# A change to a kernel

A Trainium2 kernel in Tile. Each change is traced through the code before it is run; then its result is given, and at the end why.

## The inputs

From the reference program:

~~~python
D_MODEL = 1024
BATCH = 1
SEQ = 512
DEPTH = 1
HG_HEADS = 4
HG_HD = 128
HG_WIDTH = HG_HEADS * HG_HD
HG_CHUNK = 64
NSA_HEADS = 8
NSA_KV_HEADS = 2
NSA_HD = 64
NSA_GROUP = NSA_HEADS // NSA_KV_HEADS
NSA_WIDTH = NSA_HEADS * NSA_HD
NSA_KV_WIDTH = NSA_KV_HEADS * NSA_HD
N_BRANCH = 3
CMP_BLOCK = 32
CMP_STRIDE = 16
CMP_HIDDEN = 256
SLC_BLOCK = 64
SLC_TOPK = 16
SLC_Q_CHUNK = 64
WIN = 512
WIN_Q_BLOCK = 128
MIX_WIDTH = HG_WIDTH + NSA_WIDTH
ROPE_DIM = NSA_HD // 4
ROPE_THETA = 500000.0
D_FF = 2816
CONV_W = 3
EPS = 1e-6
NEG = -1e30
IN_SIZES = [HG_WIDTH] * 4 + [NSA_WIDTH] + [NSA_KV_WIDTH] * 6 + [N_BRANCH * NSA_HEADS]
IN_COLS = sum(IN_SIZES)
kernel_name = "hymba_hgrn2_nsa_convffn_adaln"
_drawn_inputs = setup_inputs
def setup_inputs(seed: int = 0) -> dict:
    key = jax.random.key(seed)
    ks = jax.random.split(key, 24)
    f32 = jnp.float32
    def nrm(k, shape, s):
        return jax.random.normal(k, shape, f32) * s
    return {
        "x": nrm(ks[0], (BATCH, SEQ, D_MODEL), 1.0),
        "c": nrm(ks[1], (BATCH, D_MODEL), 1.0),
        "positions": (jnp.arange(SEQ, dtype=jnp.int32)[None]
                      + jax.random.randint(ks[2], (BATCH, 1), 0, 4096, dtype=jnp.int32)),
        "w_ada": nrm(ks[3], (DEPTH, D_MODEL, 6 * D_MODEL), D_MODEL ** -0.5),
        "b_ada": nrm(ks[4], (DEPTH, 6 * D_MODEL), 0.02),
        "norm1_g": 1.0 + nrm(ks[5], (DEPTH, D_MODEL), 0.02),
        "w_in": nrm(ks[6], (DEPTH, D_MODEL, IN_COLS), D_MODEL ** -0.5),
        "lb_logits": nrm(ks[7], (DEPTH + 1, HG_WIDTH), 1.0),
        "hg_norm_g": 1.0 + nrm(ks[8], (DEPTH, HG_HD), 0.02),
        "q_norm_g": 1.0 + nrm(ks[9], (DEPTH, NSA_HD), 0.02),
        "k_norm_g": 1.0 + nrm(ks[10], (DEPTH, N_BRANCH, NSA_HD), 0.02),
        "pe_cmp": nrm(ks[11], (DEPTH, 2, CMP_BLOCK, NSA_HD), 0.02),
        "w_cmp1": nrm(ks[12], (DEPTH, 2, CMP_BLOCK * NSA_HD, CMP_HIDDEN), (CMP_BLOCK * NSA_HD) ** -0.5),
        "w_cmp2": nrm(ks[13], (DEPTH, 2, CMP_HIDDEN, NSA_HD), CMP_HIDDEN ** -0.5),
        "w_out": nrm(ks[14], (DEPTH, MIX_WIDTH, D_MODEL), MIX_WIDTH ** -0.5),
        "norm2_g": 1.0 + nrm(ks[15], (DEPTH, D_MODEL), 0.02),
        "w_up": nrm(ks[16], (DEPTH, D_MODEL, 2 * D_FF), D_MODEL ** -0.5),
        "conv_w": nrm(ks[17], (DEPTH, CONV_W, 2 * D_FF), CONV_W ** -0.5),
        "conv_b": nrm(ks[18], (DEPTH, 2 * D_FF), 0.02),
        "w_down": nrm(ks[19], (DEPTH, D_FF, D_MODEL), D_FF ** -0.5),
    }
def setup_inputs(seed=0):
    import zlib
    import numpy as np
    out = dict(_drawn_inputs(seed))
    spreads = {}
    factors = {'norm1_g': 6.484,
     'hg_norm_g': 8.0,
     'q_norm_g': 8.0,
     'k_norm_g': 8.0,
     'pe_cmp': 64.0,
     'norm2_g': 17.031,
     'conv_b': 19.956}
    for name, (base, spread) in spreads.items():
        noise = np.random.default_rng([zlib.crc32(name.encode()), seed]).standard_normal(out[name].shape)
        drawn = base * np.exp(spread * noise) if base else spread * noise
        out[name] = __import__('jax').numpy.asarray(drawn.astype(out[name].dtype))
    for name, factor in factors.items():
        out[name] = (out[name] * factor).astype(out[name].dtype)
    return out
~~~

## The kernel

This version passes the check below. Parts that the changes do not touch are left out, as marked.

~~~python
from contextlib import ExitStack
import numpy as np
import concourse.bass as bass
import concourse.tile as tile
from concourse import mybir
from concourse._compat import with_exitstack
F32 = mybir.dt.float32
F32R = mybir.dt.float32r
BF16 = mybir.dt.bfloat16
I32 = mybir.dt.int32
AF = mybir.ActivationFunctionType
ALU = mybir.AluOpType
AX = mybir.AxisListType
PSUM = bass.MemoryType.PSUM
P = 128
T = 512
NT = T // P
D = 1024
KT = D // P
FF = 2816
NFF = FF // P
EPS = 1e-6
NEG = -1e30
HD = 64
NCMP = 31
WARM = 8
WARM2 = 8
NPE = 3
APOS = 1
APOS2 = 1
AHD = 3
# ... lines 32 to 34 left out
PGP = 0
FLU = 1
FO = 1
FP1 = 4
FP3 = 6
LAG = 4
AN = 70
DN = 28
L1N = 46
L0N = 19
ADN = 36
LEVELS = (1, 2, 4, 8, 16, 32, 64)
C_IDENT = 0
C_LMASK = 128
C_CMASK = C_LMASK + 64 * len(LEVELS)
C_CAUS = C_CMASK + NT * 32
C_BLK = C_CAUS + P
C_INV = C_BLK + 4
C_ANY = C_INV + 8
C_COLS = C_ANY + NT
ROPE_INV = [1.0, 0.1939227432012558, 0.03760603070259094, 0.007292664609849453,
# ... lines 56 to 76 left out
def hybrid_layer_kernel(ctx: ExitStack, tc: tile.TileContext, d: dict, out: bass.AP, dbg=None):
    nc = tc.nc
    ve, sc, gp, pe, sp = nc.vector, nc.scalar, nc.gpsimd, nc.tensor, nc.sync
    cst = ctx.enter_context(tc.tile_pool(name="cst", bufs=1))
    gran = ctx.enter_context(tc.tile_pool(name="gran", bufs=32))
    wp = ctx.enter_context(tc.tile_pool(name="wp", bufs=2))
    tp = ctx.enter_context(tc.tile_pool(name="tp", bufs=2))
    sm = ctx.enter_context(tc.tile_pool(name="sm", bufs=4))
    psum = ctx.enter_context(tc.tile_pool(name="psum", bufs=8, space=PSUM))
    ctx.enter_context(tc.manual_schedule())
    uid = [0]
    def nm(s):
        uid[0] += 1
        return f"{s}_{uid[0]}"
    def G(shape, dt=F32, s="g"):
        return gran.tile([P] + list(shape), dt, tag="g", name=nm(s))
    def PS(s="ps"):
        return psum.tile([P, 512], F32, tag="b", name=nm(s))
    def TMP(shape, dt=F32, tag="tmp"):
        n = 1
        for a in shape[1:]:
            n *= a
        if n > 256:
            return tp.tile(shape, dt, tag="t2", name=nm(tag), bufs=8)
        return tp.tile(shape, dt, tag="t1", name=nm(tag), bufs=4)
    def SM(shape, tag, dt=F32):
        return sm.tile(shape, dt, tag=tag, name=nm(tag))
    def f32(ap):
        return ap.bitcast(F32)
    def split(hi, lo, src, eng=None):
        sc.copy(hi, src)
        (eng or ve).tensor_tensor(lo, src, f32(hi), ALU.subtract)
    def mm3(o, ah, al, bh, bl, start, stop):
        pe.matmul(o, ah, bh, start=start, stop=False, skip_group_check=True)
        pe.matmul(o, ah, bl, start=False, stop=False, skip_group_check=True)
        pe.matmul(o, al, bh, start=False, stop=stop, skip_group_check=True)
    def dump(name, ap):
        if dbg is not None:
            o = nc.dram_tensor("dbg_" + name, ap.shape, F32, kind="ExternalOutput").ap()
            sp.dma_start(o, f32(ap))
            dbg.append(name)
    def emit(*streams):
        st = [[0, max(n, 1), g] for g, n in streams]
        while st:
            e = min(st, key=lambda e: e[0] / e[1])
            e[0] += 1
            try:
                next(e[2])
            except StopIteration:
                st.remove(e)
    def chain(*gens):
        for g in gens:
            yield from g
    x_view = d["x"].rearrange("b (i p) c -> p (b i) c", p=P)
    ada_view = d["w_ada"].rearrange("b (k p) c -> p (b k) c", p=P)
# ... lines 132 to 137 left out
    def load(name, shape, *pieces):
        return name, shape, pieces
    def cols256(name, view, col, k0=0, nk=KT):
        return load(name, [nk, 256], (slice(None), view[:, k0:k0 + nk, col:col + 256]))
    loads = [load("q0", [4, 512], (slice(None), win_view[:, 0:4, 2048:2560])),
# ... lines 143 to 165 left out
    def issue():
        if len(issued) < len(loads):
            name, shape, pieces = loads[len(issued)]
            raw = wp.tile([P] + shape, F32, tag="raw", name=nm("raw"))
            for sl, src in pieces:
                sp.dma_start(raw[sl], src)
            issued.append(raw)
    taken = [0]
    def take(name):
        i = taken[0]
        assert loads[i][0] == name, (loads[i][0], name)
        while len(issued) < min(i + 2, len(loads)):
            issue()
        taken[0] += 1
        return issued[i]
    def parts(raw, eng=None):
        hi = wp.tile(list(raw.shape), F32R, tag="whi", name=nm("whi"))
        lo = wp.tile(list(raw.shape), F32R, tag="wlo", name=nm("wlo"))
        split(hi, lo, raw, eng)
        return hi, lo
    ahead = []
    def piece():
        name, _, _ = loads[taken[0] - 1] if ahead_raw else loads[taken[0]]
# ... lines 189 to 201 left out
    ahead_raw = []
    def next_parts(more=True):
        if not ahead:
            piece()
        w = ahead.pop(0)
        if more:
            piece()
        return w
    crow = cst.tile([8, P], F32, name="crow")
    sp.dma_start(crow, d["c"].rearrange("b (k p) -> (b k) p", p=P))
    cb = cst.tile([P, C_COLS], F32, name="cb")
    sc.dma_start(cb, d["consts"])
    ident = cb[:, C_IDENT:C_IDENT + P]
    vrow = cst.tile([72, P], F32, name="vrow")
    sc.dma_start(vrow[0:48], d["b_ada"].rearrange("b (k p) -> (b k) p", p=P))
    sc.dma_start(vrow[48:56], d["norm1_g"].rearrange("b (k p) -> (b k) p", p=P))
    sc.dma_start(vrow[56:64], d["norm2_g"].rearrange("b (k p) -> (b k) p", p=P))
    sc.dma_start(vrow[64:72], d["lb_logits"].rearrange("b (k p) -> (b k) p", p=P))
    ada = []
    def load_ada():
        k = len(ada)
        r = []
        for s in range(2):
            t = G([KT, P], s="ada")
            sp.dma_start(t, ada_view[:, :, s * D + k * P:s * D + (k + 1) * P])
            r.append(t)
        ada.append(r)
    xs = []
    for i in range(NT):
        xi = G([D], s="x")
        sp.dma_start(xi, x_view[:, i, :])
        xs.append(xi)
    raw_f = []
    def load_f(half):
        k = 2 * half
        if half % 2 == 0:
            raw_f.append(G([4, 256], s="rawf"))
        sp.dma_start(raw_f[-1][:, k % 4:k % 4 + 2], win_view[:, k:k + 2, 512:768])
    load_ada()
    q0 = wp.tile([P, 4, 512], F32, tag="raw", name=nm("raw"))
    issued.append(q0)
    taken[0] = 1
    for half in range(2):
        sp.dma_start(q0[:, 2 * half:2 * half + 2], win_view[:, 2 * half:2 * half + 2, 2048:2560])
        load_f(half)
        load_ada()
    load_ada()
    posi = cst.tile([P, NT], I32, name="posi")
    sp.dma_start(posi, d["positions"].rearrange("b (i p) -> p (b i)", p=P))
    gains = cst.tile([P, 4, HD], F32, name="gains")
    sp.dma_start(gains[:, 0], d["q_norm_g"][0].partition_broadcast(P))
    sp.dma_start(gains[:, 1:4], d["k_norm_g"][0].partition_broadcast(P))
    ones = cst.tile([P, P], F32, name="ones")
    ve.memset(ones, 1.0)
    wrm = TMP([P, 512], BF16, tag="wrm")
    ve.memset(wrm, 1.0)
    warm = PS("warm")
    for _ in range(WARM):
        pe.matmul(warm, wrm[:, 0:P], wrm, start=True, stop=True)
    mhalf = cst.tile([P, 16], F32, name="mhalf")
    ve.memset(mhalf, -0.5)
    vps = PS()
    pe.transpose(vps[:, 0:8], crow, ident[0:8, 0:8])
    csig = cst.tile([P, 8], F32, name="csig")
    sc.activation(csig, vps[:, 0:8], AF.Tanh, scale=0.5)
    cs = cst.tile([P, 8], F32, name="cs")
    ve.scalar_tensor_tensor(cs, csig, 1.0, vps[:, 0:8], ALU.add, ALU.mult)
    ve.tensor_scalar(cs, cs, 0.5, None, ALU.mult)
    for _ in range(WARM2):
        pe.matmul(warm, wrm[:, 0:P], wrm, start=True, stop=True)
    pe.transpose(vps[:, 8:80], vrow, ident[0:72, 0:72])
    for _ in range(WARM3):
        pe.matmul(warm, wrm[:, 0:P], wrm, start=True, stop=True)
    vt = cst.tile([P, 72], F32, name="vt")
    ve.tensor_copy(vt, vps[:, 8:80])
    bsc1 = cst.tile([P, 8], F32, name="bsc1")
    ve.tensor_scalar(bsc1, vt[:, 8:16], 1.0, None, ALU.add)
    ss1 = cst.tile([P, NT], F32, name="ss1")
    rs1 = cst.tile([P, NT], F32, name="rs1")
    def rstd(o, s, scale, eps):
        n = s.shape[-1]
        ve.tensor_scalar(o, s, scale, eps, ALU.mult, ALU.add)
        gp.tensor_tensor(o, o, mhalf[:, 0:n], ALU.pow)
    xnT = [G([2, T], s="xnT") for _ in range(4)]
    def xn_flip(i):
        for half in range(2):
            ps = PS()
            for k in range(4):
                kk = half * 4 + k
                pe.transpose(ps[:, k * P:(k + 1) * P], xs[i][:, kk * P:(kk + 1) * P], ident)
            for e in range(2):
                src = ps[:, e * 256:e * 256 + 256].rearrange("p (k t) -> p k t", k=2)
                (sc.copy if e or i > 1 else ve.tensor_copy)(xnT[2 * half + e][:, :, i * P:(i + 1) * P], src)
    a1 = cst.tile([P, 8], F32, name="a1")
    sh1 = cst.tile([P, 8], F32, name="sh1")
    hT = []
    def ada_raw(k, r):
        raw = ada[k][1]
        for j in r:
            c = cs[:, j:j + 1]
            if j < 2:
                ve.tensor_scalar(raw[:, j], raw[:, j], c, None, ALU.mult)
            else:
                ve.scalar_tensor_tensor(raw[:, j % 2], raw[:, j], c, raw[:, j % 2], ALU.mult, ALU.add)
    def ada_sum(k):
        raw = ada[k][0]
        for j in range(KT):
            if j < 2:
                ve.tensor_scalar(raw[:, j], raw[:, j], cs[:, j:j + 1], None, ALU.mult)
            else:
                sc.activation(raw[:, j], raw[:, j], AF.Copy, scale=cs[:, j:j + 1])
        for w in (4, 2, 1):
            gp.tensor_tensor(raw[:, 0:w], raw[:, 0:w], raw[:, w:2 * w], ALU.add)
    def ada_pe(k, adc, es=(0, 1)):
        for e in es:
            raw = ada[k][e]
            direct = k < 3 and e == 0
            n = KT if direct else e + 1
            for j in range(n):
                pe.matmul(adc[:, e:e + 1], raw[:, j], cs[:, j:j + 1] if direct else ones[:, 0:1],
                          start=(j == 0), stop=(j == n - 1))
    def h_tile(k, adc, between=None):
        ve.tensor_tensor(sh1[:, k:k + 1], adc[:, 0:1], vt[:, k:k + 1], ALU.add)
        ve.scalar_tensor_tensor(a1[:, k:k + 1], adc[:, 1:2], bsc1[:, k:k + 1], vt[:, 48 + k:49 + k],
                                ALU.add, ALU.mult)
        h = G([2, T], F32R, s="hT")
        xk = xnT[k // 2][:, k % 2]
        sc.activation(xk, xk, AF.Identity, bias=sh1[:, k:k + 1], scale=a1[:, k:k + 1])
        sc.copy(h[:, 0], xk)
        if between is not None:
            between()
        ve.tensor_tensor(h[:, 1], xk, f32(h[:, 0]), ALU.subtract)
        hT.append(h)
    identr = cst.tile([P, P], F32R, name="identr")
    onesr = cst.tile([P, P], F32R, name="onesr")
    identb = cst.tile([P, P], BF16, name="identb")
    causb = cst.tile([P, P], BF16, name="causb")
    bsc2 = cst.tile([P, 8], F32, name="bsc2")
    lbv = cst.tile([P, 4], F32, name="lbv")
    fc1 = cst.tile([P, 4], F32, name="fc1")
    fc2 = cst.tile([P, 4], F32, name="fc2")
    fc2n = cst.tile([P, 4], F32, name="fc2n")
    def gate_tables():
        gp.tensor_copy(identb, ident)
        gp.tensor_copy(causb, cb[:, C_CAUS:C_CAUS + P])
        sc.copy(identr, ident)
        sc.copy(onesr, ones)
        ve.tensor_scalar(bsc2, vt[:, 32:40], 1.0, None, ALU.add)
        ve.tensor_tensor(lbv, vt[:, 64:68], vt[:, 68:72], ALU.subtract)
        sc.activation(lbv, lbv, AF.Tanh, scale=0.5)
        ve.tensor_scalar(fc1, lbv, 0.25, 0.75, ALU.mult, ALU.add)
        ve.tensor_scalar(fc2, lbv, -0.25, 0.25, ALU.mult, ALU.add)
        ve.tensor_scalar(fc2n, fc2, -1.0, None, ALU.mult)
    sn = cst.tile([P, NT, 8], F32, name="sn")
    co = cst.tile([P, NT, 8], F32, name="co")
    ctab = G([NT, 4, HD], s="ctab")
    stab = cst.tile([P, NT, 4, 16], F32, name="stab")
    hgg = cst.tile([P, 1], F32, name="hgg")
    sp.dma_start(hgg, d["hg_norm_g"].rearrange("b e -> e b"))
    def rope_tables():
# ... lines 362 to 364 left out
        posf = cst.tile([P, NT], F32, name="posf")
        ve.tensor_copy(posf, posi)
        ang = cst.tile([P, NT, 8], F32, name="ang")
        ve.tensor_tensor(ang, posf.unsqueeze(2).to_broadcast([P, NT, 8]),
                         cb[:, C_INV:C_INV + 8].unsqueeze(1).to_broadcast([P, NT, 8]), ALU.mult)
        rnd = cst.tile([P, NT, 8], F32, name="rnd")
        MAGIC = 12582912.0
# ... lines 372 to 388 left out
        sc.activation(co, ang, AF.Sin, scale=0.5)
# ... lines 390 to 400 left out
    def first_weights(k):
        if k % 4 == 0:
            rq[0] = take(f"q{k}") if k else q0
        w = G([2, 512], F32R, s="wq")
        raw = rq[0][:, k % 4]
        sc.copy(w[:, 0], raw)
        return w, lambda: ve.tensor_tensor(w[:, 1], raw, f32(w[:, 0]), ALU.subtract)
    def first_gates(k):
        if k % 2 == 0:
            wf[0] = G([2, 2, 256], F32R, s="wf")
            split(wf[0][:, 0], wf[0][:, 1], raw_f[k // 4][:, k % 4:k % 4 + 2], gp)
        return wf[0]
    def warm_up(n):
        for _ in range(n):
            pe.matmul(warm, wrm[:, 0:P], wrm, start=True, stop=True)
# ... lines 416 to 422 left out
        sc.activation(sq, xs[i], AF.Square, accum_out=ss1[:, i:i + 1])
# ... lines 424 to 441 left out
    for k in range(KT):
# ... lines 443 to 463 left out
                def between():
                    if 0 < k and k + 3 < KT:
                        ada_sum(k + 3)
                    if 0 < k and k + 2 < KT:
                        ada_raw(k + 2, range(3))
# ... lines 469 to 477 left out
        if k + 1 < KT:
            w, wfk = wn, wfn
    def proj_tok(res, more=True):
        a = [PS("pt") for _ in range(2)]
        for r in range(2):
            hi, lo = next_parts(more or r == 0)
            for i in range(NT):
                sl = slice(i * P, (i + 1) * P)
                o = a[i // 2][:, i % 2 * 256:i % 2 * 256 + 256]
                for kk in range(4):
                    k = 4 * r + kk
                    mm3(o, hT[k][:, 0, sl], hT[k][:, 1, sl], hi[:, kk], lo[:, kk],
                        k == 0 and i % 2 == 0, k == KT - 1)
                if r == 1 and i % 2:
                    res(i // 2, a[i // 2])
                yield
    def proj_T(res, more=True):
        for j in range(2):
            a = PS("pT")
            hi, lo = next_parts(more or j == 0)
            for k in range(KT):
                mm3(a, hi[:, k], lo[:, k], hT[k][:, 0], hT[k][:, 1], k == 0, k == KT - 1)
                if k % 2 == 1:
                    if k == KT - 1:
                        res(j, a)
                    yield
    pend = [None, None, None]
    def prep(u):
# ... lines 506 to 541 left out
        pend[:] = [cur, n1, n2]
    def preps(*units):
        for u in units:
            prep(u)
            yield
    HG = [[None] * 3 for _ in range(2)]
    def hg_forget(pr, j, a):
        h = 2 * pr + j
        if j == 0:
            HG[pr][0] = G([2, T], s="hgT")
            HG[pr][1] = G([2, T], s="hgK")
        th = TMP([P, T])
        sc.activation(th, a, AF.Tanh, scale=0.5)
        ve.tensor_scalar(HG[pr][0][:, j], th, fc2[:, h:h + 1], fc1[:, h:h + 1], ALU.mult, ALU.add)
        ve.tensor_scalar(HG[pr][1][:, j], th, fc2n[:, h:h + 1], fc2[:, h:h + 1], ALU.mult, ALU.add)
    def hg_query(pr, j, a):
        if j == 0:
            HG[pr][2] = G([2, T], s="hgQ")
        th = TMP([P, T])
        sc.activation(th, a, AF.Tanh, scale=0.5)
        ve.scalar_tensor_tensor(HG[pr][2][:, j], th, 1.0, a, ALU.add, ALU.mult)
    def forgets():
        for j in range(2):
            hg_forget(0, j, accf[j])
        yield
    QS = []
    def q_unit(i):
        def split_q(n):
            qr = n[2][:, 0, :, 0]
            qhl = G([8, 2, HD], F32R, s="qhl")
            split(qhl[:, :, 0, :], qhl[:, :, 1, :], qr)
            n.append(qhl)
        def flip_q(n):
            qs = G([8, P], F32R, s="qs")
            for half in range(2):
                ps = PS()
                for h in range(4):
                    pe.matmul(ps[:, h * P:(h + 1) * P], n[3][:, half * 4 + h].rearrange("p a e -> p (a e)"),
                              identr, start=True, stop=True)
                sc.copy(qs[:, half * 4:half * 4 + 4], ps.rearrange("p (h t) -> p h t", h=4))
            QS.append(qs)
        return accq[i].rearrange("p (a h e) -> p a h e", a=1, e=HD), i, 0, 1, split_q, flip_q
    KK = {}
    VV = G([NT, 2, 2, HD], s="VV")
# ... lines 586 to 588 left out
        def copy_v(n):
            sc.copy(VV[:, 2 * hb:2 * hb + 2, b], a[:, :, 1])
            if not KK:
                for g in range(2):
                    for e in range(2):
                        KK[g, e] = G([NT, 2, P], F32R, s="KK")
        def flip_k(n):
            kd = n[2]
            ps = PS()
            for g in range(2):
                for t in range(2):
                    pe.transpose(ps[:, (2 * g + t) * P:(2 * g + t + 1) * P],
                                 kd[:, t, g].rearrange("p a e -> p (a e)"), ident)
            sl = slice(2 * hb, 2 * hb + 2)
            for g in range(2):
                split(KK[g, 0][:, sl, b], KK[g, 1][:, sl, b],
                      ps[:, g * 256:g * 256 + 256].rearrange("p (t n) -> p t n", t=2))
        return a[:, :, 0], 2 * hb, 2 + b, 2, copy_v, flip_k
    gates = cst.tile([P, NT, 24], F32, name="gates")
    kv2 = G([2, 2, 256], s="kv2")
    acca = []
    def proj_a():
        acca.extend(PS("acca") for _ in range(NT))
        for a in range(0, KT, 2):
            hi, lo = next_parts()
            for b in range(2):
                k = a + b
                for i in range(NT):
                    sl = slice(i * P, (i + 1) * P)
                    mm3(acca[i][:, 0:280], hT[k][:, 0, sl], hT[k][:, 1, sl], hi[:, b], lo[:, b],
                        k == 0, k == KT - 1)
                yield
    def a_unit(i):
        def copy_vg(n):
            th = SM([P, 24], "gth")
            sc.activation(th, acca[i][:, 256:280], AF.Tanh, scale=0.5)
            ve.tensor_scalar(gates[:, i], th, 0.5, 0.5, ALU.mult, ALU.add)
            vd = TMP([P, 2, 2, HD], tag="vd")
            sc.copy(vd, acca[i][:, P:2 * P].rearrange("p (g e) -> p g e", e=HD).unsqueeze(2)
                    .to_broadcast([P, 2, 2, HD]))
            n.append(vd)
        def flip_kv(n):
            ps = PS()
            for b in range(2):
                for g in range(2):
                    q = b * 2 + g
                    src = n[3][:, g] if b else n[2][:, 0, g]
                    pe.transpose(ps[:, q * P:(q + 1) * P], src.rearrange("p a e -> p (a e)"), ident)
            pv = ps.rearrange("p (q u two) -> p q u two", q=4, two=2)
            kv = kv2.rearrange("p b g u -> p (b g) u")
            sc.copy(kv[0:64, :, i * 64:(i + 1) * 64], pv[0:64, :, :, 0])
            sc.copy(kv[64:128, :, i * 64:(i + 1) * 64], pv[64:128, :, :, 1])
        return acca[i][:, 0:P].rearrange("p (a g e) -> p a g e", a=1, e=HD), i, 1, 2, copy_vg, flip_kv
    def put(dct, key):
        def f(hb, a):
            dct[key, hb] = a
        return f
# ... lines 646 to 653 left out
    pet = cst.tile([P, 32], F32, name="pet")
    KC = cst.tile([P, 2, 2, 32], F32R, name="KC")
    BD = cst.tile([P, 2, 4, HD], F32, name="BD")
    FL = []
    cps = []
    def cmp_flat():
        ps = PS()
        pe.transpose(ps[:, 0:32], perow, ident[0:32, 0:32])
        ve.tensor_copy(pet, ps[:, 0:32])
        for b in range(2):
            f = G([16, 2, 32], s="flat")
            gp.memset(f[:, :, :, 31:32], 0.0)
            for g in range(2):
                for m2 in range(2):
                    src = kv2[:, b, g, 8 * m2:8 * m2 + 248].rearrange("p (n m) -> p m n", m=8)
                    (gp if g else ve).tensor_tensor(f[:, 8 * m2:8 * m2 + 8, g, 0:31], src,
                                                    pet[:, b * 16 + 8 * m2:b * 16 + 8 * m2 + 8].unsqueeze(2)
                                                    .to_broadcast([P, 8, 31]), ALU.add)
            FL.append(f)
        cps.append(PS("cps"))
    def cmp_hidden(mq):
        w1 = take(f"w1{mq}")
        for m in range(4):
            for b in range(2):
                mm = 4 * mq + m
                pe.matmul(cps[0][64 * b:64 * b + 64, 0:256], FL[b][:, mm].rearrange("p g n -> p (g n)"),
                          w1[:, b, m], start=(mm == 0), stop=(mm == 15))
            yield
    def cmp_out():
        cth = TMP([P, 256], tag="cth")
        sc.activation(cth, cps[0][:, 0:256], AF.Tanh, scale=0.5)
        chs = TMP([P, 256], tag="chs")
        ve.scalar_tensor_tensor(chs, cth, 1.0, cps[0][:, 0:256], ALU.add, ALU.mult)
        yield
        ps = PS()
        for k in range(2):
            pe.transpose(ps[:, k * P:(k + 1) * P], chs[:, k * P:(k + 1) * P], ident)
        chT = TMP([P, 2, 64], tag="chT")
        chV = TMP([P, 2, 2, 4, 32], tag="chV")
        pv = ps[:, 0:256].rearrange("p (k b g n) -> p k b g n", k=2, b=2, g=2)
        ve.tensor_scalar(chT.rearrange("p k (g n) -> p k g n", g=2), pv[:, :, 0], 0.5, None, ALU.mult)
        for k in range(2):
            for g in range(2):
                ve.tensor_scalar(chV[:, k, g], pv[:, k, 1, g].unsqueeze(1).to_broadcast([P, 4, 32]), 0.5,
                                 None, ALU.mult)
        yield
        ps = PS()
        for k in range(2):
            pe.matmul(ps[:, 0:64], w2[:, k, 0:2].rearrange("p a e -> p (a e)"), chT[:, k], start=(k == 0),
                      stop=(k == 1))
        for g in range(2):
            o = ps[:, 64 + g * HD:64 + (g + 1) * HD]
            for k in range(2):
                pe.matmul(o, chV[:, k, g].rearrange("p r n -> p (r n)"), w2[:, k, 2],
                          start=(k == 0), stop=(k == 1))
        split(KC[:, :, 0], KC[:, :, 1], ps[:, 0:64].rearrange("p (g n) -> p g n", g=2))
        for g in range(2):
            ve.tensor_tensor(BD[:, g], ps[:, 64 + g * HD:64 + (g + 1) * HD].unsqueeze(1).to_broadcast([P, 4, HD]),
                             cb[:, C_BLK:C_BLK + 4].unsqueeze(2).to_broadcast([P, 4, HD]), ALU.mult)
        yield
# ... lines 714 to 716 left out
    def attn_units():
        us = []
        for i in range(NT):
            for h in range(0, 8, 2):
                us += [(i, h + a, bs) for bs in (((0, 1),) if i < 2 else ((0,), (1,))) for a in range(2)]
            if i:
                us += [(j, None, None) for j in ((0, 1) if i == 1 else (i,))]
        return us
    def cmp_scores(i):
        ps = PS("S")
# ... lines 727 to 740 left out
    def cmp_norm(i, s3):
        su = SM([P, 8], "csu")
        ve.tensor_reduce(su, s3, AX.X, ALU.add)
        ve.reciprocal(su, su)
        gv = gates[:, i].rearrange("p (h b) -> p h b", b=3)
        ve.scalar_tensor_tensor(su, su, cb[:, C_ANY + i:C_ANY + i + 1], gv[:, :, 0], ALU.mult, ALU.mult)
        ve.tensor_tensor(s3, s3, su.unsqueeze(2).to_broadcast([P, 8, 32]), ALU.mult)
    def scores(u):
# ... lines 749 to 752 left out
        ps = PS("S")
# ... lines 754 to 766 left out
        return pt, su
    def weigh(u, st):
        i, h, bs = u
        if h is None:
# ... lines 771 to 784 left out
    def flip(u, pt):
        i, h, bs = u
        ps = PS("F")
        n = 2 if h is None else len(bs) * (i + 1)
        src = pt.rearrange("p h n -> p (h n)") if h is None else pt
        for j in range(n):
            pe.transpose(ps[:, j * P:(j + 1) * P], src[:, j * P:(j + 1) * P], ident)
        pT = TMP([P, n * P], tag="pT")
        sc.copy(pT, ps[:, 0:n * P])
        return pT
# ... lines 795 to 821 left out
        st = {}
# ... lines 823 to 834 left out
    def hg_levels(pr, res):
        TT, KS, QP = HG[pr]
        AD = G([2, NT, P], s="hgA")
# ... lines 838 to 850 left out
        L = 1
# ... lines 852 to 906 left out
    HV = [None] * 2
    HGT = [None] * 2
    def hg_value_out(pr):
        def f(hb, a):
            if hb == 0:
                HV[pr] = G([NT, 256], s="hv")
            sc.copy(HV[pr][:, 2 * hb:2 * hb + 2], a.rearrange("p (i c) -> p i c", i=2))
        return f
    def hg_gate_out(pr):
        def f(hb, a):
            if hb == 0:
                HGT[pr] = G([NT, 256], s="hgt")
            th = TMP([P, T])
            sc.activation(th, a, AF.Tanh, scale=0.5)
            ve.scalar_tensor_tensor(HGT[pr][:, 2 * hb:2 * hb + 2].rearrange("p i c -> p (i c)"), th, 1.0, a,
                                    ALU.add, ALU.mult)
        return f
# ... lines 924 to 926 left out
    def hg_mix(i):
        ps = PS("hgo")
        for h in range(4):
# ... lines 930 to 932 left out
            if i % 2:
                blocks.append((i - 1, A1_[:, j, i // 2]))
            if i >= 2:
                blocks += [(0, A2[:, j, 0, i - 2]), (1, A2[:, j, 1, i - 2])]
# ... lines 937 to 945 left out
        on = TMP([P, 4, P], tag="on")
        ve.tensor_tensor(on, ps.rearrange("p (h e) -> p h e", h=4),
                         r[:, 0:4].unsqueeze(2).to_broadcast([P, 4, P]), ALU.mult)
        for pr in range(2):
            ve.tensor_tensor(on[:, 2 * pr:2 * pr + 2], on[:, 2 * pr:2 * pr + 2],
                             HGT[pr][:, i].rearrange("p (h e) -> p h e", h=2), ALU.mult)
        ons[i] = on
    def hg_flip(i):
        on = ons.pop(i)
        ps = PS()
        for h in range(4):
            pe.transpose(ps[:, h * P:(h + 1) * P], on[:, h], ident)
        m = G([2, 4, P], F32R, s="mixH")
        pv = ps.rearrange("p (h t) -> p h t", h=4)
        sc.activation(m[:, 0], pv, AF.Copy, scale=hgg)
        ve.scalar_tensor_tensor(m[:, 1], pv, hgg, f32(m[:, 0]), ALU.mult, ALU.subtract)
        mixH[i] = m
    ada_last = []
    def flush_ada():
        while ada_last:
            for _ in ada_last.pop(0):
                pass
    def ada_half(s, q, row):
        acc = wp.tile([P, 512], F32, tag="adacc", name=nm("adacc"), bufs=2)
        c0 = s * D + q * 512
        if row:
            gp.memset(acc, 0.0)
            sp.dma_start(acc[0:1], d["b_ada"][:, c0:c0 + 512])
        for k in range(KT):
            raw = wp.tile([P, 512], F32, tag="araw", name=nm("araw"), bufs=2)
            sp.dma_start(raw, ada_view[:, k, c0:c0 + 512])
            c = cs[:, k:k + 1].to_broadcast([P, 512])
            first = not row and k == 0
            gp.tensor_tensor(acc if first else raw, raw, c, ALU.mult)
            if not first:
                gp.tensor_tensor(acc, acc, raw, ALU.add)
            if k in (3, 6) and ada_last:
                next(ada_last[0], None)
            if k == 6 and ada_last:
                ada_last.pop(0)
            yield
        return acc
    def ada_rows(s, res):
        for q in range(2):
            acc = yield from ada_half(s, q, True)
            def last(acc=acc, q=q):
                hi = TMP([P, 512], F32R, tag="rhi")
                lo = TMP([P, 512], F32R, tag="rlo")
                split(hi, lo, acc)
                yield
                ps = PS()
                pe.matmul(ps, onesr, hi, start=True, stop=False)
                pe.matmul(ps, onesr, lo, start=False, stop=True)
                sc.copy(res[:, q * 512:(q + 1) * 512], ps)
            ada_last.append(last())
    def ada_cols(s, dst, bias, gain=None):
        for q in range(2):
            acc = yield from ada_half(s, q, False)
            def last(acc=acc, q=q):
                yield
                ps = PS()
                for k in range(4):
                    pe.matmul(ps[:, k:k + 1], acc[:, k * P:(k + 1) * P], ones[:, 0:1], start=True, stop=True)
                sl = slice(4 * q, 4 * q + 4)
                ve.tensor_tensor(dst[:, sl], ps[:, 0:4], bias[:, sl], ALU.add)
                if gain is not None:
                    ve.tensor_tensor(dst[:, sl], dst[:, sl], gain[:, sl], ALU.mult)
            ada_last.append(last())
    a2 = cst.tile([P, 8], F32, name="a2")
    sh2 = cst.tile([P, 8], F32, name="sh2")
    gt1 = G([D], s="gt1")
    adas = chain(ada_cols(3, sh2, vt[:, 24:32]), ada_cols(4, a2, bsc2, vt[:, 56:64]), ada_rows(2, gt1))
    def part(g, n):
        for _ in range(n):
            if next(g, g) is g:
                return
            yield
    emit((proj_tok(put(kva, 0)), 8), (chain(forgets(), preps(*[q_unit(i) for i in range(3)])), 4))
    emit((proj_tok(put(kva, 1)), 8), (preps(q_unit(3), kv_unit(0, 0), kv_unit(0, 1), None), 4))
    emit((proj_a(), 8), (preps(kv_unit(1, 0), kv_unit(1, 1), None, None), 4))
    attn = attention()
    lev0 = hg_levels(0, As[0])
    lev1 = hg_levels(1, As[1])
    emit((proj_T(lambda j, a: hg_query(0, j, a)), 8), (preps(*[a_unit(i) for i in range(NT)]), 4))
    emit((proj_T(lambda j, a: hg_forget(1, j, a)), 8), (preps(None, None, None), 6), (part(attn, 10), 10), (part(adas, 4), 4))
    cmp_flat()
    hq1 = proj_T(lambda j, a: hg_query(1, j, a))
    hv0 = proj_tok(hg_value_out(0))
    emit((chain(part(hq1, 4), cmp_hidden(0), cmp_hidden(1), hq1), 16), (part(attn, 12), 12),
         (part(lev0, 10), 10), (part(adas, 8), 8))
    emit((chain(part(hv0, 4), cmp_hidden(2), cmp_hidden(3)), 12), (part(attn, 6), 6), (part(lev0, 4), 4),
         (part(adas, 4), 4))
    dense = chain(hv0, proj_tok(hg_value_out(1)), proj_tok(hg_gate_out(0)), proj_tok(hg_gate_out(1)))
    emit((cmp_out(), 4), (part(dense, 4), 4), (part(attn, 4), 4), (part(lev0, 4), 4), (part(adas, 2), 2))
    emit((attn, AN), (dense, DN), (lev0, L0N), (lev1, L1N), (adas, ADN))
    flush_ada()
    x1 = []
    accn = {}
    def out_nsa(q):
        hi, lo = next_parts(q < 3)
        cols = slice(256 * q, 256 * q + 256)
        xin = wp.tile([P, NT, 256], F32, tag="xin", name=nm("xin"), bufs=1)
        sp.dma_start(xin, x_view[:, :, cols])
        for b in range(2):
            a = PS("on")
            for t in range(2):
                m = mixN[2 * b + t]
                for k in range(4):
                    mm3(a[:, t * 256:t * 256 + 256], m[:, 0, k], m[:, 1, k], hi[:, k], lo[:, k],
                        k == 0, k == 3)
            tt = TMP([P, 2, 256])
            ve.tensor_tensor(tt, a.rearrange("p (i c) -> p i c", i=2),
                             gt1[:, cols].unsqueeze(1).to_broadcast([P, 2, 256]), ALU.mult)
            for t in range(2):
                if q == 0:
                    x1.append(G([D], s="x1"))
                gp.tensor_tensor(x1[2 * b + t][:, cols], xin[:, 2 * b + t], tt[:, t], ALU.add)
    wo = []
    def out_weights(r):
        raw = take(f"oh{r}")
        for e in range(2):
            hi = G([2, 512], F32R, s="woh")
            lo = G([2, 512], F32R, s="wol")
            split(hi, lo, raw[:, e].rearrange("p (c n) -> p c n", n=512))
            wo.append((hi, lo))
    h2T = []
    ss2 = cst.tile([P, NT, 2], F32, name="ss2")
    rs2 = cst.tile([P, NT], F32, name="rs2")
    hxs = {}
    ohs = {}
    def out_hg(i, half, ks):
        m = mixH[i]
        if ks[0] == 0:
            ohs[i, half] = PS("oh")
        for k in ks:
            mm3(ohs[i, half], m[:, 0, k], m[:, 1, k], wo[k][0][:, half], wo[k][1][:, half], k == 0, k == 3)
    def out_sum(i, half):
        cols = slice(half * 512, half * 512 + 512)
        tt = TMP([P, T])
        ve.tensor_tensor(tt, ohs.pop((i, half)), gt1[:, cols], ALU.mult)
        ve.tensor_tensor(x1[i][:, cols], x1[i][:, cols], tt, ALU.add)
        sq = TMP([P, T], tag="sq")
        sc.activation(sq, x1[i][:, cols], AF.Square, accum_out=ss2[:, i, half:half + 1])
    def out_norm(i):
        dump(f"mixN{i}", mixN[i])
        dump(f"mixH{i}", mixH[i])
        dump(f"x1{i}", x1[i])
        ve.tensor_tensor(ss2[:, i, 0:1], ss2[:, i, 0:1], ss2[:, i, 1:2], ALU.add)
        rstd(rs2[:, i:i + 1], ss2[:, i, 0:1], 1.0 / D, EPS)
        hxs[i] = G([D], s="hx")
        for h in range(2):
            sl = slice(512 * h, 512 * h + 512)
            ve.tensor_scalar(hxs[i][:, sl], x1[i][:, sl], rs2[:, i:i + 1], None, ALU.mult)
    hps = {}
    def h2_flip(i):
        hx = hxs.pop(i)
        for half in range(2):
            hps[half] = PS()
            for k in range(4):
                kk = half * 4 + k
                pe.transpose(hps[half][:, k * P:(k + 1) * P], hx[:, kk * P:(kk + 1) * P], ident)
    h2t = {}
    def h2_scale(half):
        t = h2t[half] = TMP([P, 4, P], tag="h2t")
        for k in range(4):
            kk = half * 4 + k
            pk = hps[half][:, k * P:(k + 1) * P]
            if half:
                ve.tensor_scalar(t[:, k], pk, a2[:, kk:kk + 1], sh2[:, kk:kk + 1], ALU.mult, ALU.add)
            else:
                sc.activation(t[:, k], pk, AF.Identity, bias=sh2[:, kk:kk + 1], scale=a2[:, kk:kk + 1])
    def h2_split(i):
        if not h2T:
            h2T.extend((G([2, T], F32R, s="h2h"), G([2, T], F32R, s="h2l")) for _ in range(KT // 2))
        sl = slice(i * P, (i + 1) * P)
        for q, (hi, lo) in enumerate(h2T):
            split(hi[:, :, sl], lo[:, :, sl], h2t[q // 2][:, q % 2 * 2:q % 2 * 2 + 2])
    cv = cst.tile([P, 176], F32, name="cv")
    def conv_weights():
        cw = d["conv_w"].rearrange("b j (k p) -> (b j k) p", p=P)
        cbv = d["conv_b"].rearrange("b (k p) -> (b k) p", p=P)
        for r in range(2):
            crw = TMP([88, P], tag="crow")
            if r == 0:
                sp.dma_start(crw, cw[0:88])
            else:
                sp.dma_start(crw[0:44], cw[88:132])
                sp.dma_start(crw[44:88], cbv)
            ps = PS()
            pe.transpose(ps[:, 0:88], crw, ident[0:88, 0:88])
            ve.tensor_copy(cv[:, r * 88:(r + 1) * 88], ps[:, 0:88])
    def out_first():
        hg_mix(0)
        yield
        out_nsa(0)
        yield
        hg_mix(1)
        hg_flip(0)
        yield
        out_nsa(1)
        yield
        hg_mix(2)
        hg_flip(1)
        yield
        out_nsa(2)
        yield
        out_weights(0)
        hg_mix(3)
        hg_flip(2)
        yield
        out_nsa(3)
        yield
        out_weights(1)
        hg_flip(3)
    emit((out_first(), 8), (adas, 14))
    flush_ada()
    gT = []
    us = {}
    ys = {}
    wts = {}
    def up_mm(st, sl, ks=range(KT)):
        if st not in us:
            us[st] = PS("u")
            if st > 1:
                wts[st] = next_parts()
        hi, lo = wts[st]
        for k in ks:
            mm3(us[st][:, sl], hi[:, k], lo[:, k], h2T[k // 2][0][:, k % 2, sl], h2T[k // 2][1][:, k % 2, sl], k == 0,
                k == KT - 1)
    def up_post(st):
        f, s = divmod(st, 2)
        u = us.pop(st)
        c = s * NFF + f
        y = TMP([P, T], tag="y")
        sc.activation(y, u, AF.Identity, bias=cv[:, 132 + c:133 + c], scale=cv[:, 88 + c:89 + c])
        ve.scalar_tensor_tensor(y[:, 1:], u[:, :T - 1], cv[:, 44 + c:45 + c], y[:, 1:], ALU.mult, ALU.add)
        ve.scalar_tensor_tensor(y[:, 2:], u[:, :T - 2], cv[:, c:c + 1], y[:, 2:], ALU.mult, ALU.add)
        ys[s] = y
        if s == 0:
            sc.activation(y, y, AF.Silu)
        else:
            gp.tensor_tensor(ys[0], ys[0], y, ALU.mult)
            if f < NFF - 2:
                g = G([2, T], F32R, s="gT")
                g = (g[:, 0], g[:, 1])
            elif f < NFF - 1:
                g = [wp.tile([P, T], F32R, tag="araw", name=nm("g20"), bufs=2) for _ in range(2)]
            else:
                g = (TMP([P, T], F32R, tag="ghi"), TMP([P, T], F32R, tag="glo"))
            split(g[0], g[1], ys[0])
            gT.append(g)
    gt2 = wp.tile([P, D], F32, tag="xin", name="gt2", bufs=1)
    ada2 = ada_rows(5, gt2)
    lo_half, hi_half, full = slice(0, 256), slice(256, 512), slice(0, 512)
    nst = 2 * NFF
    ks4 = range(4)
    out_hg(0, 0, ks4)
    out_sum(0, 0)
    out_hg(0, 1, ks4)
    conv_weights()
    out_sum(0, 1)
    out_norm(0)
    for i in range(1, NT):
# ... lines 1209 to 1219 left out
        if i < 3:
            wts[i - 1] = next_parts(False)
    up_mm(0, lo_half)
    up_mm(1, lo_half, range(FP3))
# ... lines 1224 to 1226 left out
    h2_split(3)
    up_mm(1, lo_half, range(FP3, KT))
    up_mm(0, hi_half)
    piece()
    up_mm(1, hi_half)
    for st in range(2, nst):
        up_mm(st, full)
        up_post(st - 2)
        next(ada2, None)
        if st == nst - 4:
            next(ada_last[0], None)
    steps = []
    for half in range(2):
        for k0 in range(0, NFF, 4):
            for a in range(0, min(4, NFF - k0), 2):
                steps.append((half, k0, a))
    up_post(nst - 2)
    accs = None
    for n, (half, k0, a) in enumerate(steps):
        if k0 + a == 0:
            accs = [PS("dn") for _ in range(NT)]
        hi, lo = next_parts(n + 1 < len(steps))
        if n == 1:
            up_post(nst - 1)
        if n == FLU:
            flush_ada()
        last = k0 + a + 2 == NFF
        order = [(i, b) for i in range(NT) for b in range(2)] if last else [(i, b) for b in range(2) for i in range(NT)]
        for i, b in order:
            k = k0 + a + b
            sl = slice(i * P, (i + 1) * P)
            mm3(accs[i], gT[k][0][:, sl], gT[k][1][:, sl], hi[:, b], lo[:, b], k == 0, k == NFF - 1)
            if last and b == 1:
                cols = slice(half * 512, half * 512 + 512)
                t = TMP([P, T])
                ve.tensor_tensor(t, accs[i], gt2[:, cols], ALU.mult)
                ve.tensor_tensor(t, t, x1[i][:, cols], ALU.add)
                sp.dma_start(out_view[:, i, cols], t)
_INS = ["x", "c", "positions", "w_ada", "b_ada", "norm1_g", "w_in", "lb_logits", "hg_norm_g", "q_norm_g",
        "k_norm_g", "pe_cmp", "w_cmp1", "w_cmp2", "w_out", "norm2_g", "w_up", "conv_w", "conv_b", "w_down"]
def kernel(**inputs):
    import concourse.bacc as bacc
    from concourse.bass_utils import run_bass_kernel_spmd
    nc = bacc.Bacc("TRN2", target_bir_lowering=False, num_devices=1)
    arrays, d = {}, {}
    for name in _INS + ["consts"]:
        a = shape_constants() if name == "consts" else np.ascontiguousarray(inputs[name])
        arrays[f"in_{name}"] = a
        d[name] = nc.dram_tensor(f"in_{name}", a.shape, mybir.dt.from_np(a.dtype), kind="ExternalInput").ap()
    out = nc.dram_tensor("out_x", (1, T, D), F32, kind="ExternalOutput").ap()
# ... lines 1277 to 1281 left out
~~~

## The check

Each version is built for the chip and then run in the instruction-level simulator with its race detector on. The run must end, and the outputs must be finite and agree with the reference within bounds. A version can fail by a data race, a semaphore race, a deadlock, NaN or inf, wrong values, a read of memory that it has not written, or a refusal by the build. The simulator fills memory that was never written with NaN and refuses most reads of bytes that still belong to an earlier tile. Tile gives a tile its slot at its first write; tiles of one tag take their slots in the order in which the code first writes them, while other ready work may be reordered; a deadlock over slots is found when the kernel is built.

## Change 1, to the kernel above

~~~diff
--- before.py
+++ after.py
@@ -42,7 +42,7 @@
 DN = 28
 L1N = 46
 L0N = 19
-ADN = 36
+ADN = 37
 LEVELS = (1, 2, 4, 8, 16, 32, 64)
 C_IDENT = 0
 C_LMASK = 128
@@ -267,6 +267,8 @@
     cs = cst.tile([P, 8], F32, name="cs")
     ve.scalar_tensor_tensor(cs, csig, 1.0, vps[:, 0:8], ALU.add, ALU.mult)
     ve.tensor_scalar(cs, cs, 0.5, None, ALU.mult)
+    cs32 = cst.tile([P, KT, 32], F32, name="cs32")
+    ve.tensor_copy(cs32, cs.unsqueeze(2).to_broadcast([P, KT, 32]))
     for _ in range(WARM2):
         pe.matmul(warm, wrm[:, 0:P], wrm, start=True, stop=True)
     pe.transpose(vps[:, 8:80], vrow, ident[0:72, 0:72])
@@ -960,60 +962,73 @@
         sc.activation(m[:, 0], pv, AF.Copy, scale=hgg)
         ve.scalar_tensor_tensor(m[:, 1], pv, hgg, f32(m[:, 0]), ALU.mult, ALU.subtract)
         mixH[i] = m
-    ada_last = []
-    def flush_ada():
-        while ada_last:
-            for _ in ada_last.pop(0):
-                pass
-    def ada_half(s, q, row):
-        acc = wp.tile([P, 512], F32, tag="adacc", name=nm("adacc"), bufs=2)
-        c0 = s * D + q * 512
-        if row:
+    def ada_quarter(s, q):
+        raw = wp.tile([P, KT, 256], F32, tag="aw", name=nm("aw"), bufs=1)
+        sp.dma_start(raw, ada_view[:, :, s * D + q * 256:s * D + q * 256 + 256])
+        yield
+        yield
+        ps = PS("rows")
+        for j in range(KT):
+            g = 32 * (j % 4)
+            pe.matmul(ps[g:g + 32, 0:256], cs32[:, j], raw[:, j], start=(j < 4), stop=(j >= 4),
+                      skip_group_check=True)
+        return raw, ps[:, 0:256]
+    def ada_rows(s, res):
+        for q in range(4):
+            raw, sums = yield from ada_quarter(s, q)
+            sl = slice(q * 256, q * 256 + 256)
+            hl = TMP([P, 2, 256], F32R, tag="rhl")
+            hi, lo = hl[:, 0], hl[:, 1]
+            sc.activation(hi, sums, AF.Copy, scale=1.0 / 32)
+            ve.scalar_tensor_tensor(lo, sums, 1.0 / 32, f32(hi), ALU.mult, ALU.subtract)
+            yield
+            yield
+            ps = PS()
+            pe.matmul(ps[:, 0:256], onesr, hi, start=True, stop=False)
+            pe.matmul(ps[:, 0:256], onesr, lo, start=False, stop=True)
+            ve.tensor_tensor(res[:, sl], ps[:, 0:256], res[:, sl], ALU.add)
+            yield
+    def ada_cols(s, dst, bias, gain=None):
+        for q in range(4):
+            raw, sums = yield from ada_quarter(s, q)
+            sc.activation(raw[:, 0], sums, AF.Copy, scale=1.0 / 32)
+            yield
+            yield
+            ps = PS()
+            for k in range(2):
+                pe.matmul(ps[:, k:k + 1], raw[:, 0, k * P:(k + 1) * P], ones[:, 0:1], start=True, stop=True)
+            sl = slice(2 * q, 2 * q + 2)
+            ve.tensor_tensor(dst[:, sl], ps[:, 0:2], bias[:, sl], ALU.add)
+            if gain is not None:
+                ve.tensor_tensor(dst[:, sl], dst[:, sl], gain[:, sl], ALU.mult)
+            yield
+    def ada_last(s, res):
+        aw = wp.tile([P, 4, 512], F32, tag="aw", name=nm("aw"), bufs=1)
+        sums = []
+        for q in range(2):
+            acc = aw[:, 2 + q]
+            c0 = s * D + q * 512
             gp.memset(acc, 0.0)
             sp.dma_start(acc[0:1], d["b_ada"][:, c0:c0 + 512])
-        for k in range(KT):
-            raw = wp.tile([P, 512], F32, tag="araw", name=nm("araw"), bufs=2)
-            sp.dma_start(raw, ada_view[:, k, c0:c0 + 512])
-            c = cs[:, k:k + 1].to_broadcast([P, 512])
-            first = not row and k == 0
-            gp.tensor_tensor(acc if first else raw, raw, c, ALU.mult)
-            if not first:
+            for k in range(KT):
+                raw = aw[:, k % 2]
+                sp.dma_start(raw, ada_view[:, k, c0:c0 + 512])
+                gp.tensor_tensor(raw, raw, cs[:, k:k + 1].to_broadcast([P, 512]), ALU.mult)
                 gp.tensor_tensor(acc, acc, raw, ALU.add)
-            if k in (3, 6) and ada_last:
-                next(ada_last[0], None)
-            if k == 6 and ada_last:
-                ada_last.pop(0)
-            yield
-        return acc
-    def ada_rows(s, res):
-        for q in range(2):
-            acc = yield from ada_half(s, q, True)
-            def last(acc=acc, q=q):
-                hi = TMP([P, 512], F32R, tag="rhi")
-                lo = TMP([P, 512], F32R, tag="rlo")
-                split(hi, lo, acc)
                 yield
-                ps = PS()
-                pe.matmul(ps, onesr, hi, start=True, stop=False)
-                pe.matmul(ps, onesr, lo, start=False, stop=True)
-                sc.copy(res[:, q * 512:(q + 1) * 512], ps)
-            ada_last.append(last())
-    def ada_cols(s, dst, bias, gain=None):
-        for q in range(2):
-            acc = yield from ada_half(s, q, False)
-            def last(acc=acc, q=q):
-                yield
-                ps = PS()
-                for k in range(4):
-                    pe.matmul(ps[:, k:k + 1], acc[:, k * P:(k + 1) * P], ones[:, 0:1], start=True, stop=True)
-                sl = slice(4 * q, 4 * q + 4)
-                ve.tensor_tensor(dst[:, sl], ps[:, 0:4], bias[:, sl], ALU.add)
-                if gain is not None:
-                    ve.tensor_tensor(dst[:, sl], dst[:, sl], gain[:, sl], ALU.mult)
-            ada_last.append(last())
+            hi = TMP([P, 512], F32R, tag="rhi")
+            lo = TMP([P, 512], F32R, tag="rlo")
+            split(hi, lo, acc)
+            yield
+            ps = PS()
+            pe.matmul(ps, onesr, hi, start=True, stop=False)
+            pe.matmul(ps, onesr, lo, start=False, stop=True)
+            sc.copy(res[:, q * 512:(q + 1) * 512], ps)
+            yield
     a2 = cst.tile([P, 8], F32, name="a2")
     sh2 = cst.tile([P, 8], F32, name="sh2")
     gt1 = G([D], s="gt1")
+    sp.dma_start(gt1, d["b_ada"][0, 2 * D:3 * D].partition_broadcast(P))
     adas = chain(ada_cols(3, sh2, vt[:, 24:32]), ada_cols(4, a2, bsc2, vt[:, 56:64]), ada_rows(2, gt1))
     def part(g, n):
         for _ in range(n):
@@ -1027,18 +1042,17 @@
     lev0 = hg_levels(0, As[0])
     lev1 = hg_levels(1, As[1])
     emit((proj_T(lambda j, a: hg_query(0, j, a)), 8), (preps(*[a_unit(i) for i in range(NT)]), 4))
-    emit((proj_T(lambda j, a: hg_forget(1, j, a)), 8), (preps(None, None, None), 6), (part(attn, 10), 10), (part(adas, 4), 4))
+    emit((proj_T(lambda j, a: hg_forget(1, j, a)), 8), (preps(None, None, None), 6), (part(attn, 10), 10), (part(adas, 5), 5))
     cmp_flat()
     hq1 = proj_T(lambda j, a: hg_query(1, j, a))
     hv0 = proj_tok(hg_value_out(0))
     emit((chain(part(hq1, 4), cmp_hidden(0), cmp_hidden(1), hq1), 16), (part(attn, 12), 12),
-         (part(lev0, 10), 10), (part(adas, 8), 8))
+         (part(lev0, 10), 10), (part(adas, 10), 10))
     emit((chain(part(hv0, 4), cmp_hidden(2), cmp_hidden(3)), 12), (part(attn, 6), 6), (part(lev0, 4), 4),
-         (part(adas, 4), 4))
+         (part(adas, 5), 5))
     dense = chain(hv0, proj_tok(hg_value_out(1)), proj_tok(hg_gate_out(0)), proj_tok(hg_gate_out(1)))
-    emit((cmp_out(), 4), (part(dense, 4), 4), (part(attn, 4), 4), (part(lev0, 4), 4), (part(adas, 2), 2))
+    emit((cmp_out(), 4), (part(dense, 4), 4), (part(attn, 4), 4), (part(lev0, 4), 4), (part(adas, 3), 3))
     emit((attn, AN), (dense, DN), (lev0, L0N), (lev1, L1N), (adas, ADN))
-    flush_ada()
     x1 = []
     accn = {}
     def out_nsa(q):
@@ -1157,8 +1171,7 @@
         yield
         out_weights(1)
         hg_flip(3)
-    emit((out_first(), 8), (adas, 14))
-    flush_ada()
+    emit((out_first(), 8))
     gT = []
     us = {}
     ys = {}
@@ -1189,13 +1202,14 @@
                 g = G([2, T], F32R, s="gT")
                 g = (g[:, 0], g[:, 1])
             elif f < NFF - 1:
-                g = [wp.tile([P, T], F32R, tag="araw", name=nm("g20"), bufs=2) for _ in range(2)]
+                g = wp.tile([P, 4, T], F32R, tag="aw", name=nm("g20"), bufs=1)
+                g = (g[:, 0], g[:, 1])
             else:
                 g = (TMP([P, T], F32R, tag="ghi"), TMP([P, T], F32R, tag="glo"))
             split(g[0], g[1], ys[0])
             gT.append(g)
     gt2 = wp.tile([P, D], F32, tag="xin", name="gt2", bufs=1)
-    ada2 = ada_rows(5, gt2)
+    ada2 = ada_last(5, gt2)
     lo_half, hi_half, full = slice(0, 256), slice(256, 512), slice(0, 512)
     nst = 2 * NFF
     ks4 = range(4)
@@ -1233,8 +1247,6 @@
         up_mm(st, full)
         up_post(st - 2)
         next(ada2, None)
-        if st == nst - 4:
-            next(ada_last[0], None)
     steps = []
     for half in range(2):
         for k0 in range(0, NFF, 4):
@@ -1248,8 +1260,6 @@
         hi, lo = next_parts(n + 1 < len(steps))
         if n == 1:
             up_post(nst - 1)
-        if n == FLU:
-            flush_ada()
         last = k0 + a + 2 == NFF
         order = [(i, b) for i in range(NT) for b in range(2)] if last else [(i, b) for b in range(2) for i in range(NT)]
         for i, b in order:
~~~

### Trace

1. The hunks in order.
- `ADN` 36 → 37, a pacing weight only.
- New `cs32` [P, 8, 32] fp32 in `cst`, a VectorE broadcast copy of `cs`.
- `ada_half` and `flush_ada` go. `ada_quarter` loads a [P, 8, 256] tile of tag "aw" (bufs=1) and runs eight matmuls into four 32-partition groups of `PS("rows")`. `ada_rows` and `ada_cols` work per quarter. `ada_last` uses one [P, 4, 512] "aw" tile for s = 5. `gt1` is preloaded with the bias by DMA.
- The `part(adas, …)` counts become 5, 10, 5, 3.
- `adas` and the flushes leave the `out_first` stage.
- `g20` moves from tag "araw" to one [P, 4, T] F32R tile of tag "aw".
- `ada2 = ada_last(5, gt2)`; its flush calls go.

2. Step count of `adas`. Each quarter yields 2 + 2 + 1 = 5 times; 3 × 4 quarters give 60. The parts take 5 + 10 + 5 + 3 = 23, which leaves 37 = `ADN`. `emit` runs each stream to `StopIteration`, so `sh2`, `a2` and `gt1` are complete before `out_nsa` reads `gt1`.

3. SBUF. The tags "adacc" and "araw" held 2 × 2048 + 2 × 2048 = 8192 bytes; "aw" holds 8 × 256 × 4 = 8192, and [4, 512] fp32 is the same size. `cs32` adds 1024 bytes. `hl` has n = 512, so it takes tag "t2". The growth is small, and the total cannot be formed with `loads` partly left out.

4. The matmuls of `ada_quarter`. j = 0..3 write `ps[0:32]`, `ps[32:64]`, `ps[64:96]`, `ps[96:128]`, columns 0:256, with start; j = 4..7 repeat the groups without start. Does the start at j = 1 clear the bits of group 0? The Trainium skill, "PSUM — Partial Sum Buffer", states that a start clears the bank only on the quadrants the matmul writes and that groups in different quadrants of one bank are independent. Each group fills exactly one quadrant, so j + 4 adds onto j. K is 128, so these are column tiles of one row tile, with outputs at 0/32/64/96, the positions that the Trainium skill, "TensorE: Matmul & The Clock Gate", lists. Both operands are fp32 in SBUF; all 128 partitions of `sums` are written.

5. Values. Group g holds 32 copies of partial(g) + partial(g+4). Scaling by 1/32 is exact, and the sum over 128 partitions gives 32 × (1/32) × the sum of all eight k-tiles. In `ada_cols`, `raw[:, 0]` receives that after the matmuls have read it, on the same tile; the matmul with `ones[:, 0:1]` puts column q·256 + k·128 + p on partition p, which is `dst[:, 2q + k]`; q = 3 fills columns 6:8. In `ada_rows`, `lo` = sums/32 − hi has one PSUM input, and `res[:, sl]` holds `b_ada[2D:3D]` from the new DMA before the add. The arithmetic matches the old form.

6. "aw" among the quarters. The DMA of quarter q + 1 needs the slot of quarter q. Its readers are the eight matmuls, the ScalarE copy and the two column matmuls, all written before that DMA. `sums` is read in the same step as its matmuls. The DMA holds the sync queue until those finish; they depend on PSUM slots and weight loads written earlier, so the printed lines show no backward wait. `attention` and `hg_levels` are partly left out and their PSUM holding is not judged.

7. `ada_last` in the up loop. Per q there are 8 + 1 + 1 = 10 yields, 20 in all. The loop `range(2, nst)` with nst = 44 makes 42 calls. Call 1 (st = 2) runs `gp.memset(acc, 0.0)` on `aw[:, 2]`, the first write, after the last quarter's readers. Call 9 (st = 10) splits, call 10 (st = 11) writes `gt2[:, 0:512]`; call 20 (st = 21) writes `gt2[:, 512:1024]`. `raw = aw[:, k % 2]` is written by DMA before each read; `acc` is zeroed on all partitions and then row 0 gets the bias, both on one tile and tracked. The last access to `aw` is `split(hi, lo, acc)` at st = 20. `hi` and `lo` take "t2" slots for one step beside `y` and are read at the next call. `gt2` takes the "xin" slot, whose readers in `out_nsa` come long before.

8. `g20`. `up_post(st - 2)` reaches f = 20, s = 1 with argument 41, at st = 43. `f < NFF - 2` is 20 < 20, false; `f < NFF - 1` is true. The tile takes the single "aw" slot, free since st = 20. Only `g[:, 0]` and `g[:, 1]` are written, and only those are read, as `gT[20]`. No later tile asks for "aw", so holding it to the end of the down projection blocks nothing.

9. The moved first write of `gt1`. Before, `gt1` of tag "g" took its slot at `sc.copy(res[...], ps)`. The old count: the parts gave 18 steps, s = 3 and s = 4 take 32, s = 2 q = 0 takes steps 33–40, and the copy runs at k = 6 of q = 1, step 47, late in the `AN` emit. Now `sp.dma_start(gt1, ...)` takes a slot before the first `emit` and holds it to `out_sum`. Is one of the 32 slots free throughout?

10. Live "g" tiles, from the printed lines. At the DMA: `hT` 8, `ctab` 1, and at most some opening tiles draining; a slot exists. Through the projections: `hT` 8, `ctab`, `VV`, `kv2` 3, `KK` 4, `QS` 4, `HG[0]` 3, `gt1` 1, total 23. `HG[1][0:2]` makes 25, `FL` 27, `HG[1][2]` 28, `HV[0]` 29. On top come `AD` and the other tiles of `hg_levels`, and `mixN` from `attention`, which runs 32 steps before the last emit. `kv2` falls away after `cmp_flat`, `FL` after `cmp_hidden(3)`, `ctab` after the last `prep`; `HV[1]`, `HGT[0]`, `HGT[1]` and lev1's tiles arrive while `hT` lives until `dense` ends. The allocations in `hg_levels`, `attention` and `prep` are left out, so the peak cannot be formed. The printed count stays at or below 29 with `gt1`; the diversion of `gT[20]` and `gT[21]` shows the pool full in the feed-forward stage, where `gt1` is dead in both versions.

11. Pacing. The new counts shift where `PS("rows")` and `PS()` fall among the other streams: two short PSUM tiles per quarter against one per half before. Each is read within its own step, by instructions written directly after the matmuls, so each likely returns its slot without waiting on later code.

12. Weighing. Accumulation, values, the "aw" chain and `g20` each close on a printed line. The riskiest new access is the four-quadrant accumulation in `ps`, closed by `g = 32 * (j % 4)` with `start=(j < 4)`. The open item is the longer life of `gt1` in a 32-slot pool, which would show as a slot deadlock at build time; the printed lines do not reach 32. The forecast is a pass, with that deadlock as the first alternative.

Verdict before the run: it passes the check (chance of passing: 62 in 100).

### Result

The version passed the check. It also gave the right result on a Trainium2 chip.

## Why change 1 passed

A near version deadlocked:

~~~text
DeadlockException: Deadlock detected!
Tile raw_621_3435 (needed by I-3436, InstDMACopy from kernel.py::171) is waiting for a slot of tag 'raw' of pool 'wp' (bufs=2); all of that tag's slots are held by raw_439_2558, raw_528_2993.
Tile rhi_560_3162 (needed by I-3164, InstTensorCopy from kernel.py::107) is waiting for a slot of tag 't1' of pool 'tp' (bufs=4); all of that tag's slots are held by hgtot_544_3068, hgtot_551_3109, rows_553_3120, sc3_555_3131.
If the tiles on a line above must be live at the same time, raise bufs= for their tag or give some of them another tag.
  line 1286, in kernel: with tile.TileContext(nc) as tc:
~~~

From that version to this one:

~~~diff
--- before.py
+++ after.py
@@ -973,15 +973,14 @@
             pe.matmul(ps[g:g + 32, 0:256], cs32[:, j], raw[:, j], start=(j < 4), stop=(j >= 4),
                       skip_group_check=True)
-        rows = TMP([P, 256], tag="rows")
-        sc.activation(rows, ps[:, 0:256], AF.Copy, scale=1.0 / 32)
-        yield
-        return rows
+        return raw, ps[:, 0:256]
     def ada_rows(s, res):
         for q in range(4):
-            rows = yield from ada_quarter(s, q)
+            raw, sums = yield from ada_quarter(s, q)
             sl = slice(q * 256, q * 256 + 256)
-            hi = TMP([P, 256], F32R, tag="rhi")
-            lo = TMP([P, 256], F32R, tag="rlo")
-            split(hi, lo, rows)
+            hl = TMP([P, 2, 256], F32R, tag="rhl")
+            hi, lo = hl[:, 0], hl[:, 1]
+            sc.activation(hi, sums, AF.Copy, scale=1.0 / 32)
+            ve.scalar_tensor_tensor(lo, sums, 1.0 / 32, f32(hi), ALU.mult, ALU.subtract)
+            yield
             yield
             ps = PS()
@@ -992,9 +991,11 @@
     def ada_cols(s, dst, bias, gain=None):
         for q in range(4):
-            rows = yield from ada_quarter(s, q)
+            raw, sums = yield from ada_quarter(s, q)
+            sc.activation(raw[:, 0], sums, AF.Copy, scale=1.0 / 32)
+            yield
             yield
             ps = PS()
             for k in range(2):
-                pe.matmul(ps[:, k:k + 1], rows[:, k * P:(k + 1) * P], ones[:, 0:1], start=True, stop=True)
+                pe.matmul(ps[:, k:k + 1], raw[:, 0, k * P:(k + 1) * P], ones[:, 0:1], start=True, stop=True)
             sl = slice(2 * q, 2 * q + 2)
             ve.tensor_tensor(dst[:, sl], ps[:, 0:2], bias[:, sl], ALU.add)
~~~

The resource that the near version overloaded is tag "t1" of pool `tp`. `TMP` sends a tile with `n > 256` to "t2" (`bufs=8`) and every smaller one to "t1" (`bufs=4`); that rule comes from the code.

The near version drew three [P, 256] tiles from "t1" in `ada_rows`: `rows`, `hi` and `lo`. `split(hi, lo, rows)` reads `rows`, so `rows` keeps its slot until `hi` and `lo` have theirs. The message shows `rhi_560_3162` waiting while `hgtot_544_3068`, `hgtot_551_3109`, `rows_553_3120` and `sc3_555_3131` hold all four slots. The readers of the `hgtot` tiles are not printed; likely they and those of the `sc3` tile were queued behind the stalled copy. The wait of `raw_621_3435` on tag "raw" is likely downstream. Tile found this while building, so no program existed.

In the passing version the AdaLN stream takes nothing from "t1". `hl = TMP([P, 2, 256], F32R, tag="rhl")` has n = 512 and takes one "t2" slot. Both halves are filled straight from `sums` in PSUM. `ada_cols` stages into `raw[:, 0]`, inside the "aw" tile it already holds.

The accumulation holds through `g = 32 * (j % 4)` with `start=(j < 4)`: the Trainium skill, "PSUM — Partial Sum Buffer", states that groups in different quadrants of one bank are independent. The chip run gave the right result.

The trace in hindsight. Steps 4, 5, 7 and 8 carried it. Step 3 held the closing fact, "`hl` has n = 512, so it takes tag "t2"", but used it as a space remark; step 12 named `gt1` as the deadlock risk, not "t1".

Step 10's total of 23 holds, with `ctab`, `VV` and `kv2` counted together as 3. Its 27, 28 and 29 still count `ctab`, which the step itself frees after the last `prep`, and that `prep` is written before `cmp_flat()`; the 28 and 29 also count `kv2`, and the 29 also `FL`, although `HV[0]` is first written in `part(dense, 4)`, after `cmp_hidden(3)`; on its own terms they are 26, 26 and 25. Step 6 lists the ScalarE copy among the readers of the "aw" tile; it writes `raw[:, 0]`. Step 11's count holds: per column block it is 8 PSUM tiles against 2.

Steps 3, 6 and 10 rested on left-out lines. The build settles SBUF space and the 32-slot "g" pool.

To carry over. When a change adds temporaries to a stream interleaved with others, resolve each to its real tag through the size rule of the allocation helper, and count how many must be live together against `bufs` and the other streams' holders.
